# A change to a kernel

A Trainium2 kernel in raw Bass. Each change is traced through the code before it is run; then its result is given, and at the end why.

## The inputs

From the reference program:

~~~python
D_MODEL = 1024
BATCH = 1
SEQ = 512
DEPTH = 1
DEC_BATCH = 8
DEC_SEQ = 4
PAST_LEN = 256
PAGE_SIZE = 128
HEAD_DIM = 64
H_A = 4
DSA_PAIRS = ((128, 1), (512, 4), (2048, 16))
H_B_GROUP = 2
H_B = H_B_GROUP * len(DSA_PAIRS)
H_C = 6
W_A = H_A * HEAD_DIM
W_B = H_B * HEAD_DIM
W_C = H_C * HEAD_DIM
N_BRANCH = 3
MLSTM_CHUNK = 64
FORGET_BIAS = 3.0
MOBA_BLOCK = 256
MOBA_TOPK = 3
MOBA_QCHUNK = 64
REL_BUCKETS = 32
REL_MAX_DIST = 2048
D_FF = ((8 * D_MODEL + 3 * 256 - 1) // (3 * 256)) * 256
SPLIT_SIZES = (W_A, W_A, W_A, W_A, H_A, H_A, W_B, W_B, W_B, W_C, W_C, W_C, N_BRANCH * D_MODEL)
N_IN = sum(SPLIT_SIZES)
SPLIT_IDX = [int(i) for i in np.cumsum(SPLIT_SIZES)[:-1]]
EPS = 1e-6
kernel_name = 'hybrid_mlstm_dilated_moba_decoder_step'
~~~

The reference program's inputs, by name, type and shape:

~~~text
x_prompt: float32 [1, 512, 1024]
x_sample: float32 [8, 4, 1024]
state_mlstm_C: float32 [1, 8, 4, 64, 64]
state_mlstm_n: float32 [1, 8, 4, 64]
state_mlstm_m: float32 [1, 8, 4]
cache_dsa_kv1: float32 [1, 8, 128, 2, 2, 64]
cache_dsa_kv2: float32 [1, 8, 256, 2, 2, 64]
cache_dsa_kv3: float32 [1, 8, 256, 2, 2, 64]
cache_moba_k: float32 [1, 20, 128, 6, 64]
cache_moba_v: float32 [1, 20, 128, 6, 64]
page_table: int32 [8, 2]
norm_mix: float32 [1, 1024]
w_in: float32 [1, 1024, 6408]
b_if: float32 [1, 8]
mlstm_gain: float32 [1, 256]
rel_bias: float32 [32, 12]
w_br_a: float32 [1, 256, 1024]
w_br_b: float32 [1, 384, 1024]
w_br_c: float32 [1, 384, 1024]
w_out: float32 [1, 1024, 1024]
norm_ffn: float32 [1, 1024]
w_gate_up: float32 [1, 1024, 5632]
w_down: float32 [1, 2816, 1024]
norm_final: float32 [1024]
~~~

## The kernel

This version passes the check below. Parts that the changes do not touch are left out, as marked.

~~~python
from contextlib import ExitStack
import numpy as np
import concourse.bass as bass
from concourse import mybir
ALU = mybir.AluOpType
ACT = mybir.ActivationFunctionType
AXX = mybir.AxisListType.X
F32 = mybir.dt.float32
F32R = mybir.dt.float32r
P = 128
D = 1024
KD = D // P
TP, NB, TB = 512, 8, 4
TS = NB * TB
T = TP + TS
HALF = (256, T - 256)
NT = TP // P
# ... lines 18 to 46 left out
C_ID, C_CM, C_SM, C_BM, C_NM = 0, 128, 256, 288, 296
# ... lines 48 to 74 left out
        self.eng, self.sem, self.n = eng, sem, 0
# ... lines 76 to 81 left out
    def then(self, ins):
        self.do(ins)
        self.sync()
# ... lines 85 to 94 left out
def build(nc, I, O, X):
    with ExitStack() as ctx:
# ... lines 97 to 101 left out
        def sem(name):
            if name not in sems:
                sems[name] = ctx.enter_context(nc.semaphore(name))
            return sems[name]
# ... lines 106 to 117 left out
        ident = con[:, C_ID:C_ID + P]
        rowc = keep("rowc", [HA, R_W])
        vecs = keep("vecs", [P, 26])
        ones = keep("ones", [P, P])
        eps = keep("eps", [P, 1])
        one = keep("one", [P, 1])
        spare = keep("spare", [P, 1])
        rstd = keep("rstd", [P, T])
        ssq = keep("ssq", [P, T])
        xT = keep("xT", [P, KD, T])
        h_hi = keep("h_hi", [P, KD, T], F32R)
        h_lo = keep("h_lo", [P, KD, T], F32R)
# ... lines 130 to 159 left out
        Sc = Map(a_s)("Sc", [P, 5, TP])
        PTs = m("PTs", [P, 2, TP])
        mx = m("mx", [P, 4])
# ... lines 163 to 169 stand in the diff
        vrow = m("vrow", [26, P])
        m = Map(a_v, 15360)
        oh = m("oh", [33, 4, REV])
# ... lines 173 to 223 left out
        mg_hi = m("mg_hi", [P, KD, T], F32R)
        mt = m("mt", [P, 2, T])
        mg_lo = Map(a_q)("mg_lo", [P, KD, T], F32R)
# ... lines 227 to 232 left out
        acc = ctx.enter_context(nc.psum_tensor("acc", [P, 8, 512], F32))
        def two(ap, half):
            return ap[:, HALF[0] * half:HALF[0] + HALF[1] * half]
        w_in, w_gu, w_dn, w_out = I["w_in"][0], I["w_gate_up"][0], I["w_down"][0], I["w_out"][0]
        def rows(w, k0, k1, c0, n):
# ... lines 238 to 243 left out
        loads.append(([(0, 0, rows(w_in, 0, KD, 1024, 32)), (0, 32, rows(w_in, 0, KD, 1028, 96))], P))
        blocks.append((0, KD, P, 0))
        for c in list(range(0, 1024, 256)) + list(range(N_QKV, N_GATE, 256)):
            add_load([(0, 0, rows(w_in, 0, KD, c, 256))], KD)
# ... lines 248 to 282 left out
        holder, before = {}, {}
# ... lines 284 to 318 left out
        def load_weights(sp, n):
            parts, ncol = loads[n]
            if n >= 3:
                sp.wait_ge(w_lo_done, last_block[n - 3] + 1)
            for k0, c0, src in parts:
                k, mcol = src.shape[1], src.shape[2]
                dst = raw[:, n % 3, k0 * ncol:(k0 + k) * ncol].rearrange("p (k n) -> p k n", n=ncol)
                sp.dma_start(dst[:, :, c0:c0 + mcol], src).then_inc(w_loaded[n % 3], 16)
        def split_hi(act, w):
# ... lines 328 to 331 left out
            nc.scalar.activation(split_block(w_hi, w), raw_block(w), ACT.Copy).then_inc(w_hi_done, 1)
        def split_lo(dve, w):
            dve.wait_ge(w_hi_done, w + 1)
            nc.vector.tensor_tensor(split_block(w_lo, w), raw_block(w), split_block(w_hi, w).bitcast(F32),
                                    ALU.subtract).then_inc(w_lo_done, 1)
        def products(pe, side, w, x_hi, x_lo, kx=0, part=None, late=False):
# ... lines 338 to 363 left out
        turns = [w for w, (n, _) in enumerate(kinds) if n[0] in "kv"]
        k_stores = [t for t, w in enumerate(turns) if kinds[w][0] in ("kb", "kc")]
        v_turns = [t for t, w in enumerate(turns) if kinds[w][0][0] == "v"]
# ... lines 367 to 370 left out
        caches = (I["cache_dsa_kv1"], I["cache_dsa_kv2"], I["cache_dsa_kv3"])
# ... lines 372 to 410 left out
        for u, (i, heads) in enumerate(units):
# ... lines 412 to 435 left out
        for n, (_, q) in enumerate(ring_order):
            ring_count.append((ring_count[n - 4] if n >= 4 else 0) + (16 if q < 3 else 256))
        def ring_tiles(what, q):
            n = ring_order.index((what, q))
# ... lines 440 to 446 stand in the diff
            def _(sp):
                def beside():
                    yield 2.6
                    sp.wait_ge(sem("rstd_done"), 2)
                    for h in range(HA):
                        p = par(h)
                        sp.dma_start(C0n[p:p + HD, :, h // 2, 0:HD], I["state_mlstm_C"][0, :, h].rearrange("b k v -> k b v")).then_inc(sem("st_in"), 16)
                        sp.dma_start(C0n[p:p + HD, :, h // 2, HD], I["state_mlstm_n"][0, :, h].rearrange("b k -> k b"),
# ... lines 455 to 461 left out
                    pages = [sp.value_load(I["page_table"][n // 2:n // 2 + 1, n % 2:n % 2 + 1], min_val=0, max_val=19)
                             for n in range(16)]
                    when = (0.4, 0.41, 0.42, 0.43, 1.5, 1.95, 2.4, 2.85, 3.3, 3.6, 4.75, 5.0)
                    for n, time in enumerate(when):
# ... lines 466 to 482 left out
                        else:
                            cache = I["cache_moba_k"] if what == "k" else I["cache_moba_v"]
                            for m, page in enumerate(pages):
                                src = cache[0, bass.ds(page, 1)].rearrange("o p h d -> p (o h d)")
                                sp.dma_start(ring[n % 4][:, m, :], src[:, P * (q - 3):P * (q - 2)]).then_inc(ring_in[n % 4], 16)
                        if n == 3:
                            sp.wait_ge(sem("rev_out"), 16)
                            for head in range(HEADS):
# ... lines 491 to 493 left out
                                src = bass.AP(X["rev"].tensor, REV * head + TP - 1 - w,
                                              [[4 * HEADS * REV, NB], [HEADS * REV - 1, TB], [1, w + TB]])
                                sp.dma_start(S4[r0:r0 + TS, q, 2 * P - w:2 * P + TB], src
# ... lines 497 to 516 stand in the diff
                             allow_slow_non_contiguous=True).then_inc(sem("row_in"), 16)
                sp.dma_start(scan[:, :, :], X["scan"]).then_inc(sem("row_in"), 16)
                sp.dma_start(rowc[:, :], X["rowc"]).then_inc(sem("row_in"), 16)
                sp.dma_start(oh[:, :, :], X["oh"]).then_inc(sem("oh_in"), 16)
                sp.dma_start(rb[0:32, :], I["rel_bias"]).then_inc(sem("oh_in"), 16)
                for n in range(2, len(loads)):
                    if n >= 3:
                        side.until(last_block[n - 3])
                    load_weights(sp, n)
# ... lines 526 to 533 left out
                sp.wait_ge(sem("y_stored"), 16 * (NT + 1))
            @blk.gpsimd
            def _(pool):
                st = Steps(pool, sem("pool_step"))
# ... lines 538 to 543 stand in the diff
                nc.gpsimd.memset(rb[32:33, :], 1.0).then_inc(sem("rb_one"), 1)
                pool.wait_ge(sem("rb_one"), 1)
# ... lines 546 to 561 stand in the diff
                nc.gpsimd.memset(QpA[:, :, :, :], 0.0).then_inc(sem("qpa_zero"), 1)
                pool.wait_ge(sem("qpa_zero"), 1)
                nc.gpsimd.memset(hA[:, NT], 0.0).then_inc(sem("ha_zero"), 1)
                pool.wait_ge(sem("tab_ev"), 8)
# ... lines 566 to 570 left out
                pool.dma_start(X["rev"], X["tab"].broadcast_to([P, HEADS * REV])).then_inc(sem("rev_out"), 16)
# ... lines 572 to 607 left out
                nc.gpsimd.nop().then_inc(sem("qpad_zero"), 1)
# ... lines 609 to 611 left out
                nc.gpsimd.nop().then_inc(sem("qs_zero"), 1)
                pool.wait_ge(sem("o_mm"), len(segs))
                st.then(nc.gpsimd.memset(S4[0:HD, 0, 0:P], NEG))
                nc.gpsimd.nop().then_inc(sem("s4_low"), 1)
                for k in range(KD):
# ... lines 617 to 619 left out
                    nc.gpsimd.nop().then_inc(sem("mg_done"), 1)
# ... lines 621 to 625 left out
                    pool.wait_ge(sem(f"st_stored{b}"), 16 * HA)
            @blk.tensor
            def _(pe):
# ... lines 629 to 634 stand in the diff
                        out = acc[:, 6, P * i:P * i + n] if i < NT else acc[:, 7, 64:64 + TS]
                        nc.tensor.matmul(out, ones[0:n, :], diag[0:n, i, 0:n], start=True, stop=True).then_inc(sem("rstd_mm"), 1)
                def bias_rows():
# ... lines 638 to 641 left out
                    for n, kind in enumerate((1, 2, 3, 0)):
# ... lines 643 to 650 left out
                def turn():
                    for t, w in enumerate(turns):
# ... lines 653 to 657 left out
                        for i in range(NT):
                            ins = nc.tensor.transpose(acc[:, 2, P * i:P * (i + 1)], src[:, P * i:P * (i + 1)], ident)
# ... lines 660 to 662 left out
                        nc.tensor.transpose(acc[0:TS, 2, 0:P], src[:, TP:T], ident).then_inc(sem("tok_tr"), 1)
                def mlstm():
                    yield 3.45
                    pe.wait_ge(sem("rows_done"), 2)
                    for i in range(NT):
                        nc.tensor.transpose(acc[:, 3, HA * i:HA * (i + 1)], rA[:, P * i:P * (i + 1)], ident[0:HA, 0:HA])
                        nc.tensor.transpose(acc[:, 3, 16 + HA * i:16 + HA * (i + 1)], m_row[:, P * i:P * (i + 1)], ident[0:HA, 0:HA])
                    nc.tensor.transpose(acc[0:TS, 3, 32:36], rA[:, TP:T], ident[0:HA, 0:HA])
                    nc.tensor.transpose(acc[0:TS, 3, 36:40], m_row[:, TP:T], ident[0:HA, 0:HA])
                    pe.wait_ge(sem("tails_done"), 1)
                    nc.tensor.transpose(acc[0:TS, 3, 40:44], tails[:, 0:TS], ident[0:HA, 0:HA])
                    nc.tensor.transpose(acc[0:TS, 3, 44:48], tails[:, TS:2 * TS], ident[0:HA, 0:HA]).then_inc(sem("bytok_tr"), 1)
# ... lines 675 to 814 left out
                def sample():
# ... lines 816 to 822 left out
                    def turn_k(n):
# ... lines 824 to 829 left out
                        for c in range(NC4[q]):
                            ins = nc.tensor.transpose(acc[:, 6 + n % 2, P * c:P * (c + 1)], tiles[:, NC4[q] * b + c, :], ident)
# ... lines 832 to 848 left out
                def second_norm():
                    yield n_wout + 0.6
                    pe.wait_ge(sem("ssq2_done"), KD)
                    for half in range(2):
                        ins = nc.tensor.matmul(acc[:, 6 + half, 0:HALF[half]], ones[:, :], two(ssq, half), start=True, stop=True)
                    ins.then_inc(sem("ssq_mm"), 1)
                def sample_outputs():
                    yield T_SA + T_P
                    pe.wait_ge(sem("p4"), 1)
                    for c in range(6):
                        ins = nc.tensor.transpose(acc[:, 3 + c // 4, P * (c % 4):P * (c % 4 + 1)],
                                                  S4[:, c // 2, P * (c % 2):P * (c % 2 + 1)], ident)
                    for g in range(3):
                        ins = nc.tensor.transpose(acc[0:TS, 5, P * g:P * (g + 1)], S4[:, g, 2 * P:2 * P + TS], ident)
# ... lines 863 to 871 left out
                    for m, q in enumerate(Q_ORDER):
                        tiles, done, count = ring_tiles("v", q)
                        half, g = divmod(q, 3)
                        for b in range(NB):
# ... lines 876 to 879 left out
                            for c in range(NC4[q]):
                                p4 = PT4[:, g, 2 - NC4[q] + c, HD * half:HD * (half + 1)].rearrange("p (h n) -> p h n", h=2)
                                ins = nc.tensor.matmul(out, tiles[:, NC4[q] * b + c, :], p4[:, :, TB * b:TB * (b + 1)],
# ... lines 883 to 908 stand in the diff
                        return lambda half, k: pe.wait_ge(sem("mg_lo_done"), k + 1)
                    if w == n_wout:
                        return lambda half, k: pe.wait_ge(sem("h2_lo_done"), k + 1)
# ... lines 912 to 914 left out
                for w in range(n_all):
# ... lines 916 to 922 left out
                    else:
                        products(pe, side, w, h_hi, h_lo, part=tile_split(w), late=w == n_wout)
                pe.wait_ge(sem("ssq3_done"), KD - 1)
                pe.wait_ge(acc_ev, n_sum)
                for i in range(NT + 1):
                    n = P if i < NT else TS
                    nc.tensor.matmul(acc[0:n, 7, i:i + 1], ssq[:, P * i:P * i + n], ones[:, 0:1], start=True, stop=False)
                    if i == 0:
                        pe.wait_ge(sem("sq3_done"), KD)
                    ins = nc.tensor.matmul(acc[0:n, 7, i:i + 1], sq[:, (KD - 1) % 2, P * i:P * i + n], ones[:, 0:1],
                                           start=False, stop=True)
                ins.then_inc(sem("rt_mm"), 1)
                pe.wait_ge(sem("xg_done"), KD)
                for i in range(NT + 1):
# ... lines 937 to 940 left out
                    for k in range(KD):
                        ins = nc.tensor.transpose(acc[0:n, 2 * (i % 3) + k // 4, P * (k % 4):P * (k % 4 + 1)],
                                                  xT[:, k, P * i:P * i + n], ident)
                    ins.then_inc(sem("y_tr"), 1)
            @blk.scalar
            def _(act):
# ... lines 947 to 956 stand in the diff
                    nc.scalar.copy(rstd[:, 0:TP], acc[:, 6, :]).then_inc(sem("rstd_done"), 1)
                    nc.scalar.copy(rstd[:, TP:T], acc[:, 7, 64:64 + TS]).then_inc(sem("rstd_done"), 1)
                def bias_rows():
                    for n, kind in enumerate((1, 2, 3, 0)):
# ... lines 961 to 963 left out
                        nc.scalar.copy(tab[0:m, n, 0:512], acc[0:m, b, 0:512]).then_inc(sem("tab_ev"), 1)
                        nc.scalar.copy(tab[0:m, n, 512:REV], acc[0:m, b + 1, 0:REV - 512]).then_inc(sem("tab_ev"), 1)
                def turn():
                    yield 4
                    act.wait_ge(sem("va_one"), 1)
                    for t, w in enumerate(turns):
# ... lines 970 to 984 left out
                        nc.scalar.copy(pr, src).then_inc(sem("tok_done"), 1)
                        yield w + 1 + 13 / 16
                        act.wait_ge(sem("tok_tr"), 2 * t + 2)
                        nc.scalar.copy(sa, ssrc).then_inc(sem("tok_done"), 1)
                def mlstm():
# ... lines 990 to 992 left out
                    nc.scalar.activation(rB[:, :], rB[:, :], ACT.Ln, bias=one[0:HA, :]).then_inc(sem("ln_done"), 1)
# ... lines 994 to 998 left out
                    a.then(nc.scalar.copy(by_tok[:, 0:32], acc[:, 3, 0:32]))
                    a.then(nc.scalar.copy(by_tok[0:TS, 32:48], acc[0:TS, 3, 32:48]))
                    a.then(nc.scalar.activation(e_m[:, 0:16], by_tok[:, 16:32], ACT.Exp, scale=-1.0))
                    nc.scalar.activation(e_m[0:TS, 16:20], by_tok[0:TS, 36:40], ACT.Exp, scale=-1.0).then_inc(sem("bytok_done"), 1)
                    for h in range(HA):
                        yield 4.1 + 0.2 * h
                        act.wait_ge(sem("g_mm"), h + 1)
                        nc.scalar.copy(G[:, h, :], acc[:, 4 + h, :]).then_inc(sem("g_ev"), 1)
# ... lines 1007 to 1009 left out
                    for u in range(HA * NT):
                        h, i = divmod(u, NT)
                        if i == 0:
# ... lines 1013 to 1018 left out
                            nc.scalar.copy(zp[p:p + HD, h % 2, :], kT[p:p + HD, h // 2, 0:TP]).then_inc(sem("zp_in"), 1)
# ... lines 1020 to 1037 left out
                    nc.scalar.activation(rs[:, :], rs[:, :], ACT.Sqrt, bias=eps[:, :], scale=1.0 / HD).then_inc(sem("rs_std"), 1)
                def exps(u):
# ... lines 1040 to 1043 left out
                    nc.scalar.activation(s, s, ACT.Exp, bias=mx[:, u % 4:u % 4 + 1],
                                         accum_out=dn[:, u % 4:u % 4 + 1]).then_inc(sem("e_done"), 1)
# ... lines 1046 to 1060 left out
                def turned(n):
# ... lines 1062 to 1066 left out
                    nc.scalar.copy(PTs[:, n % 2, 0:w], acc[:, 6, 0:w]).then_inc(sem("pt_ev"), 1)
# ... lines 1068 to 1096 left out
                def gates():
                    for w in range(n_proj, n_merge):
                        if info[w][0] == "gate":
# ... lines 1100 to 1102 left out
                            nc.scalar.activation(gs[j % 2][:, r, :], gs[j % 2][:, r, :], ACT.Tanh, scale=0.5).then_inc(sem("g_tanh"), 1)
                def sample():
                    for n in range(6 * NB):
# ... lines 1106 to 1110 left out
                        nc.scalar.copy(KTs[:, n % 2, 0:w], acc[:, 6 + n % 2, 0:w]).then_inc(sem("kt_ev"), 1)
                def sample_softmax():
                    for g in range(3):
                        yield T_SA + T_P - 0.3 + 0.05 * g
                        act.wait_ge(sem("mx4"), 1)
                        nc.scalar.activation(S4[:, g, :], S4[:, g, :], ACT.Exp, bias=mx4[:, g:g + 1],
                                             accum_out=dn4[:, g:g + 1]).then_inc(sem("e4"), 1)
                    yield T_SA + T_P + 0.1
                    act.wait_ge(sem("pt4"), 1)
                    nc.scalar.copy(PT4[:, 0:2, :, :].rearrange("p g c n -> p (g c n)"), acc[:, 3, :]).then_inc(sem("pt4_ev"), 1)
                def merge():
                    yield n_proj + 11.6
                    act.wait_ge(sem("o4"), 6)
                    for k in range(8):
# ... lines 1125 to 1127 left out
                        nc.scalar.copy(y_hi[:, k, :], qT[:, k, :]).then_inc(sem("y_hi_done"), 1)
                    for w in range(n_proj, n_merge):
                        if info[w][0] == "br":
# ... lines 1131 to 1133 left out
                            nc.scalar.activation(mg_hi[:, k, :], mt[:, 0, :], ACT.Copy, scale=0.5).then_inc(sem("mg_hi_done"), 1)
                    for k in range(KD):
                        yield n_merge + k + 1.03
                        act.wait_ge(acc_ev, sum_at[n_merge + k] + 2)
                        nc.scalar.activation(h_hi[:, k, :], xT[:, k, :], ACT.Copy, scale=vecs[:, 8 + k:9 + k]).then_inc(sem("h2_hi_done"), 1)
                        if k >= 2:
                            act.wait_ge(sem("ssq2_done"), k - 1)
                        nc.scalar.activation(sq[:, k % 2, :], xT[:, k, :], ACT.Square).then_inc(sem("sq2_done"), 1)
                def feed():
                    yield n_wout + 0.7
                    act.wait_ge(sem("ssq_mm"), 1)
                    for half in range(2):
                        nc.scalar.activation(two(rstd, half), acc[:, 6 + half, 0:HALF[half]], ACT.Sqrt, bias=eps[:, :],
                                             scale=1.0 / D).then_inc(sem("std_done"), 1)
                    for w in range(n_wout, n_gu):
# ... lines 1149 to 1155 left out
                        else:
                            k = 2 * j + r - 2
                            act.wait_ge(sem("s_done"), k + 1)
                            nc.scalar.copy(s_hi[:, k, :], gx[:, r - 2, :]).then_inc(sem("s_hi_done"), 1)
                    nc.scalar.activation(spare[:, :], one[:, :], ACT.Sqrt)
                    for k in range(KD):
                        w = n_gu + 6 * (k // 2) + 4 + k % 2
                        yield w + 1.1
                        act.wait_ge(acc_ev, sum_at[w - 4] + 2)
                        if k >= 2:
# ... lines 1166 to 1185 stand in the diff
                    if w + 1 < n_all:
                        split_hi(act, w + 1)
                side.until(n_all + 2)
                act.wait_ge(sem("rt_mm"), 1)
                act.wait_ge(sem("rt_set"), 1)
                nc.scalar.activation(rt[:, 0:NT], acc[:, 7, 0:NT], ACT.Sqrt, bias=eps[:, :], scale=1.0 / D).then_inc(sem("rt_std"), 1)
                nc.scalar.activation(rt[0:TS, NT:NT + 1], acc[0:TS, 7, NT:NT + 1], ACT.Sqrt, bias=eps[0:TS, :],
                                     scale=1.0 / D).then_inc(sem("rt_std"), 1)
                act.wait_ge(sem("rt_done"), 1)
                for i in range(NT + 1):
                    n = P if i < NT else TS
                    act.wait_ge(sem("y_tr"), i + 1)
                    nc.scalar.activation(o_st[0:n, i, 0:512], acc[0:n, 2 * (i % 3), :], ACT.Copy, scale=rt[0:n, i:i + 1]).then_inc(sem("y_left"), 1)
            @blk.vector
            def _(dve):
                v = Steps(dve, sem("dve_step"))
                def evac(w, half):
                    if w < n_proj:
# ... lines 1204 to 1207 left out
                        if name == "if":
                            v.do(nc.vector.tensor_tensor(two(i_row, half), src[0:HA], r[0:HA], ALU.mult))
                            v.then(nc.vector.tensor_tensor(two(f_row, half), src[32:32 + HA], r[32:32 + HA], ALU.mult))
                            nc.vector.nop().then_inc(acc_ev, 1)
# ... lines 1212 to 1225 left out
                        if name in ("ka", "qb", "qc"):
                            nc.vector.scalar_tensor_tensor(two(dst, half), src, SCALE, r, ALU.mult, ALU.mult).then_inc(acc_ev, 1)
                        else:
                            nc.vector.tensor_tensor(two(dst, half), src, r, ALU.mult).then_inc(acc_ev, 1)
                    elif w < n_merge and info[w][0] == "gate":
# ... lines 1231 to 1240 left out
                        nc.vector.tensor_tensor(two(gs[j % 2][:, r, :], half), src, two(rstd, half), ALU.mult).then_inc(acc_ev, 1)
                    elif w < n_merge:
                        k = info[w][1]
                        g, n = gs[(k // 2) % 2], k % 2
                        for c in ((0,) if half == 0 else (1, 2)):
# ... lines 1246 to 1250 left out
                            for hf in range(2):
                                idx, src, ready = summed(w, 2 * c + hf)
                                dve.wait_ge(mm_done, ready)
                                nc.vector.scalar_tensor_tensor(two(gated_part(k, c), hf), two(g[:, 2 * c + n, :], hf), 1.0, src,
                                                               ALU.add, ALU.mult).then_inc(acc_ev, 1)
                            dve.wait_ge(acc_ev, summed(w, 2 * c + 1)[0] + 1)
                            nc.vector.nop().then_inc(sem("gated"), 1)
                    elif w < n_wout:
# ... lines 1259 to 1261 left out
                        nc.vector.tensor_tensor(two(xT[:, k, :], half), src, two(xT[:, k, :], half), ALU.add).then_inc(acc_ev, 1)
                        if half == 1:
                            dve.wait_ge(sem("h2_hi_done"), k + 1)
                            nc.vector.scalar_tensor_tensor(h_lo[:, k, :], xT[:, k, :], vecs[:, 8 + k:9 + k],
                                                           h_hi[:, k, :].bitcast(F32), ALU.mult, ALU.subtract).then_inc(sem("h2_lo_done"), 1)
                            add_squares(k, "sq2_done", "ssq2_done")
                    elif w < n_gu:
# ... lines 1269 to 1280 left out
                        nc.vector.tensor_tensor(two(dst, half), src, two(rstd, half), ALU.mult).then_inc(acc_ev, 1)
                        if half == 1 and r >= 2:
                            dve.wait_ge(acc_ev, idx + 1)
                            v.then(nc.vector.tensor_tensor(gx[:, r - 2, :], gx[:, r - 2, :], sg[:, r - 2, :], ALU.mult))
                            nc.vector.nop().then_inc(sem("s_done"), 1)
                    else:
# ... lines 1287 to 1292 left out
                        nc.vector.tensor_tensor(two(xT[:, k, :], half), src, two(xT[:, k, :], half), ALU.add).then_inc(acc_ev, 1)
# ... lines 1294 to 1302 left out
                def feed():
                    for k in range(KF):
                        yield n_wout + 4 * (k // 2) + 3 + k % 2 + 0.26
                        dve.wait_ge(sem("s_hi_done"), k + 1)
                        nc.vector.tensor_tensor(s_lo[:, k, :], gx[:, k % 2, :], s_hi[:, k, :].bitcast(F32),
                                                ALU.subtract).then_inc(sem("s_lo_done"), 1)
                def merge():
                    for k in range(8):
                        yield n_proj + (11.75 if k < 4 else 12.02)
                        dve.wait_ge(sem("y_hi_done"), k + 1)
                        nc.vector.tensor_tensor(y_lo[:, k, :], qT[:, k, :], y_hi[:, k, :].bitcast(F32), ALU.subtract).then_inc(sem("y_lo_done"), 1)
                    for w in range(n_proj, n_merge):
                        if info[w][0] == "br":
# ... lines 1316 to 1318 left out
                            nc.vector.scalar_tensor_tensor(mg_lo[:, k, :], mt[:, 0, :], 0.5, mg_hi[:, k, :].bitcast(F32),
                                                           ALU.mult, ALU.subtract).then_inc(sem("mg_lo_done"), 1)
                def rstd_rows():
# ... lines 1322 to 1324 left out
                    for i in range(NT + 1):
                        nc.vector.tensor_scalar(diag[:, i, :], ident, ssx[:, i:i + 1], None, ALU.mult).then_inc(sem("diag_done"), 1)
                    dve.wait_ge(sem("rstd_done"), 2)
                def mlstm():
# ... lines 1329 to 1334 left out
                    nc.vector.nop().then_inc(sem("f_ready"), 1)
# ... lines 1336 to 1347 left out
                    nc.vector.nop().then_inc(sem("rows_done"), 1)
# ... lines 1349 to 1356 left out
                    nc.vector.nop().then_inc(sem("rows_done"), 1)
# ... lines 1358 to 1363 left out
                    nc.vector.nop().then_inc(sem("ws_arg"), 1)
# ... lines 1365 to 1389 left out
                    for h in range(HA):
# ... lines 1391 to 1393 left out
                        for i in range(NT):
# ... lines 1395 to 1398 left out
                            if i == 0:
                                if h >= 1:
                                    dve.wait_ge(sem("a_o"), h)
                                nc.vector.tensor_tensor(kw[:, 0:NT, :], ka_tok[:, 0:NT, HD * h:HD * (h + 1)],
                                                        ws[:, h:16:HA].unsqueeze(2).broadcast_to([P, NT, HD]), ALU.mult).then_inc(sem("kw_done"), 1)
# ... lines 1404 to 1406 left out
                            nc.vector.tensor_tensor(PT[:, A_OFF[i]:A_OFF[i] + n], acc[:, 3 + u % 3, 0:n],
                                                    W[:, u % 2, 0:n], ALU.mult).then_inc(sem("pt_done"), 1)
# ... lines 1409 to 1418 left out
                    nc.vector.nop().then_inc(sem("qp_done"), 1)
# ... lines 1420 to 1433 left out
                    nc.vector.tensor_tensor(SPT, acc[0:TS, 4, 0:HA * TS], Swt, ALU.mult).then_inc(sem("spt_done"), 1)
# ... lines 1435 to 1448 left out
                    nc.vector.nop().then_inc(sem("oa_read"), 1)
# ... lines 1450 to 1452 left out
                    for h in range(HA):
# ... lines 1454 to 1459 left out
                        nc.vector.nop().then_inc(sem("vb_done"), 1)
# ... lines 1461 to 1469 left out
                        nc.vector.nop().then_inc(sem("cn_done"), 1)
# ... lines 1471 to 1475 left out
                    nc.vector.nop().then_inc(sem("rs_arg"), 1)
# ... lines 1477 to 1480 left out
                    nc.vector.nop().then_inc(sem("hn_done"), 1)
                    yield T_MS + 5.02
                    dve.wait_ge(sem("oa_done"), 1)
                    for pr in range(2):
                        dve.wait_ge(sem("ya_tr"), pr + 1)
                        for b, c0, c1 in ((3 + 2 * pr, 0, TP), (4 + 2 * pr, TP, T)):
                            nc.vector.scalar_tensor_tensor(qT[:, pr, c0:c1], acc[:, b, 0:c1 - c0], vecs[:, 24 + pr:25 + pr],
                                                           oaT[:, pr, c0:c1], ALU.mult, ALU.mult).then_inc(sem("ya_done"), 1)
# ... lines 1489 to 1513 left out
                def normal(u):
                    dve.wait_ge(sem("e_done"), u + 1)
                    v.then(nc.vector.reciprocal(dn[:, u % 4:u % 4 + 1], dn[:, u % 4:u % 4 + 1]))
                    nc.vector.tensor_scalar(scores_in(u), scores_in(u), dn[:, u % 4:u % 4 + 1], None,
                                            ALU.mult).then_inc(sem("p_done"), 1)
# ... lines 1519 to 1550 left out
                def sample():
# ... lines 1552 to 1561 left out
                    nc.vector.nop().then_inc(sem("q4"), 1)
# ... lines 1563 to 1568 left out
                    v.then(nc.vector.tensor_tensor(new, acc[:, 2, 0:3 * TS].rearrange("p (g n) -> p g n", n=TS),
                                                   con[:, C_NM:C_NM + TS].unsqueeze(1).broadcast_to([P, 3, TS]), ALU.add))
                    v.then(nc.vector.tensor_tensor(new.rearrange("p g (b t) -> p g b t", t=TB), new.rearrange("p g (b t) -> p g b t", t=TB),
                                                   nb4[:, :, :].unsqueeze(2).broadcast_to([P, 3, NB, TB]), ALU.add))
                def queries():
                    for m, q in enumerate(Q_ORDER):
# ... lines 1575 to 1588 left out
                        nc.vector.nop().then_inc(sem("qpad_done"), 1)
                def sample_softmax():
# ... lines 1591 to 1596 left out
                    v.then(nc.vector.tensor_copy(mx4[0:HD, 0:3], mx4[0:HD, 3:4].broadcast_to([HD, 3])))
                    v.then(nc.vector.tensor_scalar(mx4[:, 0:3], mx4[:, 0:3], -1.0, None, ALU.mult))
                    nc.vector.nop().then_inc(sem("mx4"), 1)
# ... lines 1600 to 1602 left out
                    v.then(nc.vector.tensor_copy(dn4[0:HD, 0:3], dn4[0:HD, 3:4].broadcast_to([HD, 3])))
                    v.then(nc.vector.reciprocal(dn4[:, 0:3], dn4[:, 0:3]))
                    nc.vector.tensor_tensor(S4[:, :, :], S4[:, :, :], dn4[:, 0:3].unsqueeze(2).broadcast_to([P, 3, 2 * P + TS]),
                                            ALU.mult).then_inc(sem("p4"), 1)
                def sample_collect():
# ... lines 1608 to 1612 left out
                    dve.wait_ge(sem("o4"), 6)
                    for h in range(2):
                        p = HD * h
                        nc.vector.tensor_copy(qT[p:p + HD, 2:8, TP:T],
# ... lines 1617 to 1646 stand in the diff
                    if w + 1 < n_all:
                        split_lo(dve, w + 1)
                    side.until(w + 0.5)
                    evac(w, 0)
# ... lines 1651 to 1657 left out
                for i in range(NT + 1):
                    n = P if i < NT else TS
                    dve.wait_ge(sem("y_tr"), i + 1)
                    nc.vector.tensor_scalar(o_st[0:n, i, 512:D], acc[0:n, 2 * (i % 3) + 1, :], rt[0:n, i:i + 1], None,
                                            ALU.mult).then_inc(sem("y_right"), 1)
# ... lines 1663 to 1669 left out
def kernel(**inputs):
# ... lines 1671 to 1674 left out
    arrays.update(con=wide_constants(), rowc=row_constants(), scan=scan_constants(), oh=bias_selectors())
    aps = {name: nc.dram_tensor("in_" + name, a.shape, mybir.dt.from_np(a.dtype), kind="ExternalInput").ap()
           for name, a in arrays.items()}
    outs = [nc.dram_tensor(f"out_{i}", shape, F32, kind="ExternalOutput").ap()
            for i, shape in enumerate(OUT_SHAPES)]
# ... lines 1680 to 1684 left out
~~~

## The check

Each version is built for the chip and then run in the instruction-level simulator with its race detector on. The run must end, and the outputs must be finite and agree with the reference within bounds. A version can fail by a data race, a semaphore race, a deadlock, NaN or inf, wrong values, a read of memory that it has not written, or a refusal by the build. The simulator fills memory that was never written with NaN and refuses most reads of bytes that still belong to an earlier tile.

## Change 1, to the kernel above

~~~diff
--- before.py
+++ after.py
@@ -163,7 +163,7 @@
         dn = m("dn", [P, 4])
         m = Map(a_a)
         x_tok = m("x_tok", [P, NT + 1, D])
-        xg = m("xg", [P, 2, KD, P])
+        xg = m("xg", [P, KD, TS])
         xsq = m("xsq", [P, D])
         diag = m("diag", [P, NT + 1, P])
         ssx = m("ssx", [P, NT + 1])
@@ -440,7 +440,12 @@
             return ring[n % 4], ring_in[n % 4], ring_count[n]
         def gated_part(k, c):
             return mt[:, c, :] if c < 2 else sq[:, k % 2, :]
-        x_order = (0, 1, NT, 2, 3)
+        HB = HALF[0]
+        def x_bank(k, half):
+            return acc[:, 4 * half + k // 2, HB * (k % 2):HB * (k % 2 + 1)]
+        def x_pair(b):
+            return (xT[:, 2 * (b % 4):2 * (b % 4) + 2, HB * (b // 4):HB * (b // 4 + 1)],
+                    acc[:, b, :].rearrange("p (k n) -> p k n", n=HB))
         A_OFF = (0, 512, 896, 1152)
         with nc.Block() as blk:
             @blk.sync
@@ -497,20 +502,15 @@
                                              ).then_inc(sem("mask_in"), 16)
                 side = Side(beside())
                 sp.dma_start(con[:, C_ID:C_ID + P], X["con"][:, C_ID:C_ID + P]).then_inc(sem("con_in"), 16)
-                sp.dma_start(vrow[0:8, :], I["norm_mix"].rearrange("o (k p) -> (o k) p", p=P)).then_inc(sem("vec_in"), 16)
                 for i in (0, 1, NT, 2, 3):
                     if i < NT:
                         sp.dma_start(x_tok[:, i, :], I["x_prompt"][0, P * i:P * (i + 1), :]).then_inc(sem(f"x_in{i}"), 16)
                     else:
                         sp.dma_start(x_tok[0:TS, i, :], I["x_sample"].rearrange("b t d -> (b t) d")).then_inc(sem(f"x_in{i}"), 16)
-                    if i == 0:
-                        sp.dma_start(vrow[8:16, :], I["norm_ffn"].rearrange("o (k p) -> (o k) p", p=P)).then_inc(sem("vec_in"), 16)
-                        sp.dma_start(vrow[16:24, :], I["norm_final"].rearrange("(k p) -> k p", p=P)).then_inc(sem("vec_in"), 16)
-                        sp.dma_start(vrow[24:26, :], I["mlstm_gain"].rearrange("o (k p) -> (o k) p", p=P)).then_inc(sem("vec_in"), 16)
                     if i == 1:
                         load_weights(sp, 0)
+                load_weights(sp, 1)
                 sp.dma_start(con[:, P:C_W], X["con"][:, P:C_W]).then_inc(sem("masks_in"), 16)
-                load_weights(sp, 1)
                 sp.dma_start(bif[:, :], I["b_if"].rearrange("o (c h) -> (o h) c", c=2),
                              allow_slow_non_contiguous=True).then_inc(sem("row_in"), 16)
                 sp.dma_start(m0_row[:, :], I["state_mlstm_m"].rearrange("o b h -> (o h) b"),
@@ -538,6 +538,7 @@
                 st.then(nc.gpsimd.memset(ones[:, :], 1.0))
                 st.then(nc.gpsimd.memset(eps[:, :], EPS))
                 st.then(nc.gpsimd.memset(one[:, :], 1.0))
+                nc.gpsimd.nop().then_inc(sem("one_set"), 1)
                 st.then(nc.gpsimd.memset(zp[HD:P, 0, :], 0.0))
                 st.then(nc.gpsimd.memset(zp[0:HD, 1, :], 0.0))
                 nc.gpsimd.nop().then_inc(sem("zp_zero"), 1)
@@ -546,16 +547,11 @@
                 nc.gpsimd.memset(ssx[:, :], 1.0).then_inc(sem("ssx_set"), 1)
                 pool.wait_ge(sem("ssx_set"), 1)
                 pool.wait_ge(sem("vecs_done"), 1)
-                for m, i in enumerate(x_order):
-                    n = P if i < NT else TS
-                    pool.wait_ge(sem("x_ev"), m + 1)
-                    if m >= 2:
-                        pool.wait_ge(sem("h_lo_done"), m - 1)
-                    nc.gpsimd.tensor_tensor(xg[:, m % 2, :, 0:n], xT[:, :, P * i:P * i + n],
-                                            vecs[:, 0:KD].unsqueeze(2).broadcast_to([P, KD, n]), ALU.mult).then_inc(sem("xg_made"), 1)
-                    pool.wait_ge(sem("xg_made"), m + 1)
-                pool.wait_ge(sem("x_tr"), NT + 1)
-                pool.wait_ge(sem("h_lo_done"), NT + 1)
+                pool.wait_ge(sem("xs_ev"), 1)
+                nc.gpsimd.tensor_tensor(xg[:, :, :], xT[:, :, TP:T], vecs[:, 0:KD].unsqueeze(2).broadcast_to([P, KD, TS]),
+                                        ALU.mult).then_inc(sem("xg_made"), 1)
+                pool.wait_ge(sem("xs_lo"), 1)
+                pool.wait_ge(sem("x_tr"), 8)
                 pool.wait_ge(sem("rstd_done"), 2)
                 nc.gpsimd.memset(va_tok[:, :, :, HD:HD + 1], 1.0).then_inc(sem("va_one"), 1)
                 pool.wait_ge(sem("va_one"), 1)
@@ -629,6 +625,8 @@
                 def rstd_rows():
                     yield 1.5
                     pe.wait_ge(sem("ssx_set"), 1)
+                    pe.wait_ge(sem("xt_dve"), 6)
+                    pe.wait_ge(sem("xt_act"), 2)
                     for i in range(NT + 1):
                         n = P if i < NT else TS
                         pe.wait_ge(sem("diag_done"), i + 1)
@@ -883,26 +881,40 @@
                                                        start=False, stop=m == 5 and b == NB - 1 and c == NC4[q] - 1,
                                                        skip_group_check=True)
                         ins.then_inc(sem("o4"), 1)
-                def x_turned(n):
-                    i = x_order[n]
-                    rows = P if i < NT else TS
+                def x_turned(i, ks):
                     pe.wait_ge(sem(f"x_in{i}"), 16)
-                    if n >= 2:
-                        pe.wait_ge(sem("x_ev"), n - 1)
-                    for k in range(KD):
-                        ins = nc.tensor.transpose(acc[:, 2 + 2 * (n % 2) + k // 4, P * (k % 4):P * (k % 4) + rows],
-                                                  x_tok[0:rows, i, P * k:P * (k + 1)], ident[0:rows, 0:rows])
-                    ins.then_inc(sem("x_tr"), 1)
+                    for k in ks:
+                        ins = nc.tensor.transpose(x_bank(k, i // 2)[:, P * (i % 2):P * (i % 2 + 1)],
+                                                  x_tok[:, i, P * k:P * (k + 1)], ident)
+                        if i % 2 and k % 2:
+                            ins.then_inc(sem("x_tr"), 1)
                 pe.wait_ge(sem("con_in"), 16)
-                x_turned(0)
                 pe.wait_ge(sem("vec_in"), 64)
                 nc.tensor.transpose(acc[:, 7, 0:26], vrow[:, :], ident[0:26, 0:26]).then_inc(sem("v_tr"), 1)
-                for n in range(1, NT + 1):
-                    x_turned(n)
+                x_turned(0, range(KD))
+                x_turned(1, range(KD))
+                pe.wait_ge(sem("vecs_done"), 1)
+                pe.wait_ge(sem(f"x_in{NT}"), 16)
+                for k in range(KD):
+                    ins = nc.tensor.transpose(acc[:, 7, TS * k:TS * (k + 1)], x_tok[0:TS, NT, P * k:P * (k + 1)],
+                                              ident[0:TS, 0:TS])
+                ins.then_inc(sem("xs_tr"), 1)
+                x_turned(2, range(KD - 2))
+                pe.wait_ge(sem("xs_ev"), 1)
+                x_turned(2, range(KD - 2, KD))
+                x_turned(3, range(KD))
                 side = Side(rstd_rows(), bias_rows(), turn(), mlstm(), attention(), sample(), sample_outputs(), second_norm())
+                def first_tile(half, k):
+                    if k == 0:
+                        pe.wait_ge(sem("xt_dve"), 1 + half)
+                        if half:
+                            pe.wait_ge(sem("xs_lo"), 1)
+                    pe.wait_ge(sem("h_lo_done"), KD * half + k + 1)
                 def tile_split(w):
                     if w == 0:
-                        return lambda half, k: pe.wait_ge(sem("h_lo_done"), HALF[0] // P if half == 0 else NT + 1)
+                        return first_tile
+                    if w == 1:
+                        return lambda half, k: k or pe.wait_ge(sem("xt_dve"), 3 + half)
                     if info.get(w, ("",))[0] == "br":
                         return lambda half, k: pe.wait_ge(sem("y_lo_done"), k + 1)
                     if w == n_merge:
@@ -947,10 +959,9 @@
                 a = Steps(act, sem("act_step"))
                 def rstd_rows():
                     yield 0.1
-                    act.wait_ge(sem("ssx_set"), 1)
-                    for i in range(NT + 1):
-                        n = P if i < NT else TS
-                        a.then(nc.scalar.activation(xsq[0:n, :], x_tok[0:n, i, :], ACT.Square, accum_out=ssx[0:n, i:i + 1]))
+                    for b in (4, 5):
+                        nc.scalar.copy(*x_pair(b)).then_inc(sem("xt_act"), 1)
+                    squares(3), squares(NT)
                     nc.scalar.activation(ssx[:, :], ssx[:, :], ACT.Sqrt, bias=eps[:, :], scale=1.0 / D).then_inc(sem("std_done"), 1)
                     yield 1.3
                     act.wait_ge(sem("rstd_mm"), NT + 1)
@@ -1166,20 +1177,32 @@
                             act.wait_ge(sem("ssq3_done"), k - 1)
                         nc.scalar.activation(sq[:, k % 2, :], xT[:, k, :], ACT.Square).then_inc(sem("sq3_done"), 1)
                         nc.scalar.activation(xT[:, k, :], xT[:, k, :], ACT.Copy, scale=vecs[:, 16 + k:17 + k]).then_inc(sem("xg_done"), 1)
+                def squares(i):
+                    n = P if i < NT else TS
+                    act.wait_ge(sem(f"x_in{i}"), 16)
+                    a.then(nc.scalar.activation(xsq[0:n, :], x_tok[0:n, i, :], ACT.Square, accum_out=ssx[0:n, i:i + 1]))
+                def x_hi(half):
+                    for k in range(KD):
+                        act.wait_ge(sem("x_tr"), 4 * half + k // 2 + 1)
+                        nc.scalar.activation(h_hi[:, k, HB * half:HB * (half + 1)], x_bank(k, half), ACT.Copy,
+                                             scale=vecs[:, k:k + 1]).then_inc(sem("h_hi_done"), 1)
+                act.dma_start(vrow[0:8, :], I["norm_mix"].rearrange("o (k p) -> (o k) p", p=P)).then_inc(sem("vec_in"), 16)
+                act.dma_start(vrow[8:16, :], I["norm_ffn"].rearrange("o (k p) -> (o k) p", p=P)).then_inc(sem("vec_in"), 16)
+                act.dma_start(vrow[16:24, :], I["norm_final"].rearrange("(k p) -> k p", p=P)).then_inc(sem("vec_in"), 16)
+                act.dma_start(vrow[24:26, :], I["mlstm_gain"].rearrange("o (k p) -> (o k) p", p=P)).then_inc(sem("vec_in"), 16)
+                act.wait_ge(sem("one_set"), 1)
+                nc.scalar.activation(spare[:, :], one[:, :], ACT.Sqrt)
                 act.wait_ge(sem("v_tr"), 1)
                 nc.scalar.copy(vecs[:, :], acc[:, 7, 0:26]).then_inc(sem("vecs_done"), 1)
-                def x_copied(m):
-                    i = x_order[m]
-                    n = P if i < NT else TS
-                    act.wait_ge(sem("x_tr"), m + 1)
-                    b = 2 + 2 * (m % 2)
-                    nc.scalar.copy(xT[:, :, P * i:P * i + n].rearrange("p (b k) n -> p b k n", b=2),
-                                   acc[:, b:b + 2, :].rearrange("p b (k n) -> p b k n", n=P)[:, :, :, 0:n]).then_inc(sem("x_ev"), 1)
-                x_copied(0)
-                x_copied(1)
+                act.wait_ge(sem("ssx_set"), 1)
+                squares(0)
+                act.wait_ge(sem("vecs_done"), 1)
+                x_hi(0)
+                act.wait_ge(sem("xs_tr"), 1)
+                nc.scalar.copy(xT[:, :, TP:T], acc[:, 7, 0:KD * TS].rearrange("p (k n) -> p k n", n=TS)).then_inc(sem("xs_ev"), 1)
                 split_hi(act, 0)
-                for m in range(2, NT + 1):
-                    x_copied(m)
+                squares(1), squares(2)
+                x_hi(1)
                 side = Side(rstd_rows(), bias_rows(), turn(), mlstm(), attention(), gates(), sample(), sample_softmax(), merge(), feed())
                 for w in range(n_all):
                     side.until(w + 0.05)
@@ -1617,30 +1640,30 @@
                                               acc[p:p + HD, 7, 0:6 * HD].rearrange("p (q n) -> p q n", n=HD)[:, :, TS * h:TS * (h + 1)]
                                               ).then_inc(sem("y4"), 1)
                 dve.wait_ge(sem("vecs_done"), 1)
-                def x_hi(m):
-                    i = x_order[m]
-                    n = P if i < NT else TS
-                    dve.wait_ge(sem("x_ev"), m + 1)
-                    nc.vector.tensor_tensor(h_hi[:, :, P * i:P * i + n], xT[:, :, P * i:P * i + n],
-                                            vecs[:, 0:KD].unsqueeze(2).broadcast_to([P, KD, n]), ALU.mult).then_inc(sem("h_hi_done"), 1)
-                def x_lo(m):
-                    i = x_order[m]
-                    n = P if i < NT else TS
-                    dve.wait_ge(sem("h_hi_done"), m + 1)
-                    dve.wait_ge(sem("xg_made"), m + 1)
-                    nc.vector.tensor_tensor(h_lo[:, :, P * i:P * i + n], xg[:, m % 2, :, 0:n], h_hi[:, :, P * i:P * i + n].bitcast(F32),
-                                            ALU.subtract).then_inc(sem("h_lo_done"), 1)
-                x_hi(0)
-                x_hi(1)
+                def x_lo(half):
+                    for k in range(KD):
+                        dve.wait_ge(sem("h_hi_done"), KD * half + k + 1)
+                        sl = slice(HB * half, HB * (half + 1))
+                        nc.vector.scalar_tensor_tensor(h_lo[:, k, sl], x_bank(k, half), vecs[:, k:k + 1],
+                                                       h_hi[:, k, sl].bitcast(F32), ALU.mult, ALU.subtract).then_inc(sem("h_lo_done"), 1)
+                def x_kept(b):
+                    nc.vector.tensor_copy(*x_pair(b)).then_inc(sem("xt_dve"), 1)
                 x_lo(0)
+                x_kept(0)
+                dve.wait_ge(sem("xs_ev"), 1)
+                nc.vector.tensor_tensor(h_hi[:, :, TP:T], xT[:, :, TP:T], vecs[:, 0:KD].unsqueeze(2).broadcast_to([P, KD, TS]),
+                                        ALU.mult).then_inc(sem("xs_hi"), 1)
+                split_lo(dve, 0)
+                x_kept(1)
+                dve.wait_ge(sem("xg_made"), 1)
+                dve.wait_ge(sem("xs_hi"), 1)
+                nc.vector.tensor_tensor(h_lo[:, :, TP:T], xg[:, :, :], h_hi[:, :, TP:T].bitcast(F32),
+                                        ALU.subtract).then_inc(sem("xs_lo"), 1)
+                x_kept(2)
+                x_kept(3)
                 x_lo(1)
-                split_lo(dve, 0)
-                x_hi(2)
-                x_hi(3)
-                x_lo(2)
-                x_hi(4)
-                x_lo(3)
-                x_lo(4)
+                x_kept(6)
+                x_kept(7)
                 side = Side(rstd_rows(), mlstm(), attention(), sample(), queries(), sample_softmax(), sample_collect(), merge(), feed())
                 for w in range(n_all):
                     side.until(w + 0.25)
~~~

### Trace

1. Hunks in order.
 - `xg` shrinks from [P,2,KD,P] to [P,KD,TS], so `xsq`, `diag`, `ssx` and `vrow` move down in `a_a`.
 - `x_order` gives way to `x_bank` (PSUM bank 4*half+k//2, 256 columns) and `x_pair`.
 - SP loses the four `vrow` loads, and `load_weights(sp, 1)` moves up.
 - Pool gains `one_set`, and its xg loop becomes one product for the 32 sample columns.
 - PE `rstd_rows` gains waits on `xt_dve` and `xt_act`.
 - The PE transposes go to banks 0-7, and `tile_split` is new for w 0 and 1.
 - ACT `rstd_rows` copies banks 4 and 5 and takes two squares. The ACT prologue issues the `vrow` DMAs and runs `x_hi`.
 - The DVE prologue runs `x_lo`, `x_kept` and the sample split.

2. Are shapes and indices consistent? HB = 256 and HALF = (256, 288). `x_bank(0,0)` is bank 0 columns 0:256, `x_bank(3,0)` is bank 1 columns 256:512, and `x_bank(7,1)` is bank 7 columns 256:512. Tile i writes 128 columns at 128*(i%2) of half i//2, so tiles 0 and 1 fill half 0 and tiles 2 and 3 fill half 1. `x_pair(6)` is `xT[:, 4:6, 256:512]` with bank 6, which holds k = 4, 5 of half 1. DVE keeps 0, 1, 2, 3, 6, 7 and ACT keeps 4, 5. The sample copy fills TP:T. All of xT is written.

3. `x_tr` counts: the increment fires when i and k are both odd. Tile 1 gives 1..4 at k = 1, 3, 5, 7, and tile 3 gives 5..8. ACT waits for `4 * half + k // 2 + 1`: k=0 half 0 needs 1, k=7 half 0 needs 4, k=4 half 1 needs 7, k=7 half 1 needs 8. Each value means that the whole bank is written by both tiles, since PE matmuls complete in program order.

4. Does bank 7 carry three lives safely? The `vrow` transpose writes columns 0:26, ACT copies it and raises `vecs_done`, and PE waits for that before the sample transposes (0:256). ACT's copy raises `xs_ev`. `x_turned(2, range(KD - 2))` touches only banks 4-6, and k = 6, 7 come after `pe.wait_ge(sem("xs_ev"), 1)`. No PE write meets a reader there.

5. PE matmuls against the parked x. `first_tile` waits at k=0 for `xt_dve` 1 or 2, and w=1 for 3 or 4. Those are the copies of banks 0, 1, 2, 3 in the DVE order. The accumulation banks of `products` lie in left-out lines; the waits fit w=0 on banks 0, 1 and w=1 on 2, 3. DVE `x_lo(0)` reads of bank 0 precede `x_kept(0)` on DVE, a strict FIFO queue, and ACT's reads precede through `h_hi_done`. PE `rstd_rows` writes banks 6 and 7 only after `xt_dve` 6 and `xt_act` 2, so all eight banks are free.

6. Are h_hi and h_lo complete before use? Half 0, k waits `h_lo_done` k+1; half 1 waits 8+k+1, up to 16, and k=0 also waits `xs_lo`. `xs_lo` follows `xs_hi` and `xg_made`. Column range 256:544 is covered by `x_lo(1)` and the sample part. h_hi follows because each h_lo waits for its h_hi.

7. Two readers in one bank. ACT `x_hi` k=0 raises `h_hi_done` 1, and DVE then reads bank 0 columns 0:256 while ACT goes on to k=1, bank 0 columns 256:512. Nothing orders these. The Trainium skill's PSUM page counts reads by ScalarE and VectorE in one bank and quadrant as a collision on silicon. The same pattern returns in half 1, and ACT's `x_pair(4)` copy is not ordered against DVE's `x_lo(1)` read of bank 4. No write takes part, so as a data race it needs a detector that judges read against read. Whether the simulator's one does is not shown. This remains open.

8. Deadlock? PE: `vec_in`, v_tr, tiles 0 and 1, `vecs_done`, sample, tile 2, `xs_ev`, tile 3. ACT: `one_set`, v_tr, `vecs_done`, `ssx_set`, square 0, `x_hi(0)` on tiles 0 and 1, `xs_tr`, `xs_ev`, split_hi 0, squares 1 and 2, `x_hi(1)`. DVE: `x_lo(0)`, kept 0, `xs_ev`, split_lo 0 (its w_hi comes after xs_ev on ACT), kept 1, `xg_made` from Pool on `xs_ev`, then `x_lo(1)`. PE reaches tile 3 before any w=0 wait, so `x_hi(1)` gets `x_tr` 8. At PE 1.5, `xt_act` 2 comes from the ACT side step 0.1, which needs only finished work, and `xt_dve` 6 precedes DVE's side. No cycle appears.

9. Statistics: squares run for 0, 1, 2, 3 and NT, each waits `x_in` and passes through `a.then`, so `xsq` reuse and `ssx` are ordered; the Sqrt over `ssx` follows. `ssx_set` is waited before square 0. `squares` is defined after the generator, but the generator body runs only once `Side` drives it, past the definition.

10. Vector constants: four ACT DMAs add 16 each to `vec_in`, and PE waits for the full 64, so no partial count is trusted. ACT waits `vecs_done` before scaling; DVE and Pool wait for it too. The early `spare` Sqrt reads `one`, which `one_set` covers after `st.then`.

11. Reuse of `a_a`: Pool's `va_tok` memset waits `xs_lo` (xg read), `x_tr` 8 (PE done with x_tok, sample included since issued earlier) and `rstd_done` 2 (squares, diag). The arrays shrank, so space is no issue. Whether a left-out line still names `x_ev` or an old `h_lo_done` count cannot be seen; the shown users are all replaced.

12. Operand legality: `scalar_tensor_tensor` in `x_lo` has one PSUM tensor input and one in SBUF; ACT reads PSUM and writes SBUF; Pool touches only SBUF. ACT may issue a DMA. Values: h_hi is the rounded x*g and h_lo the remainder of the same product, as before.

13. Weighing: counts, banks against PE writes, coverage and progress all close. The riskiest new access is the w=0 matmul into a bank that still holds x, closed by `pe.wait_ge(sem("xt_dve"), 1 + half)`. The remaining risk is the unordered ACT and DVE reads of one bank in step 7, which would show as B if reads alone count. The forecast is a pass, with B next.

Verdict before the run: it passes the check (chance of passing: 66 in 100).

### Result

The version failed with a data race.

~~~text
PsumBankConflict: PSUM bank conflict (core 0): DVE READ(acc) and the earlier Activation READ(acc) both use PSUM bank 0, partitions 0-31, and nothing orders them: the earlier instruction is Activation instruction #9 and engine DVE is only synchronized with Activation instructions through #8.
Prior Instruction I-9832 : ACT Activation wait:S[x_tr]>=1 out=[dt.float32r@h_hi_59_set+544:[[4352, 128], [1, 256]]] in=[dt.float32@acc_set+256:[[4096, 128], [1, 256]], 0, dt.float32@vecs_51_set+1:[[26, 128], [1, 1]], 0] func=ActivationFunctionType.Copy  update:S[h_hi_done]++1
Current Instruction I-11159 : DVE TensorScalarPtr wait:S[h_hi_done]>=1 out=[dt.float32r@h_lo_60_set:[[4352, 128], [1, 256]]] in=[dt.float32@acc_set:[[4096, 128], [1, 256]], dt.float32@vecs_51_set:[[26, 128], [1, 1]], dt.float32@h_hi_59_set:[[4352, 128], [1, 256]]] op0=AluOpType.mult reverse0=False op1=AluOpType.subtract reverse1=False apply_transpose=False is_tensor_scalar_addr=False is_scalar_tensor_tensor=True is_tensor_tensor_scan=False negate_second_output=False  update:S[h_lo_done]++1
~~~

## Trying a fix

Step 7 already found this fault. I-9832 is ACT's `x_hi(0)` at k=1, `acc_set+256`; I-11159 is DVE's `x_lo(0)` at k=0, `acc_set`, waiting only for `h_hi_done` 1. Step 7's second pair, `x_pair(4)` against `x_lo(1)`, needs mending too, with bank 5 likewise.

~~~diff
--- before.py
+++ after.py
@@ -961,4 +961,5 @@
                     yield 0.1
                     for b in (4, 5):
+                        act.wait_ge(sem("h_lo_done"), KD + 2 * (b - 3))
                         nc.scalar.copy(*x_pair(b)).then_inc(sem("xt_act"), 1)
                     squares(3), squares(NT)
@@ -1643,5 +1644,5 @@
                 def x_lo(half):
                     for k in range(KD):
-                        dve.wait_ge(sem("h_hi_done"), KD * half + k + 1)
+                        dve.wait_ge(sem("h_hi_done"), KD * half + 2 * (k // 2) + 2)
                         sl = slice(HB * half, HB * (half + 1))
                         nc.vector.scalar_tensor_tensor(h_lo[:, k, sl], x_bank(k, half), vecs[:, k:k + 1],
~~~

DVE now starts on a bank only after both of ACT's scaled reads: counts 2, 4, 6, 8, then 10 to 16. ACT copies banks 4 and 5 after `h_lo_done` 10 and 12, when DVE has left them. The new waits close no cycle, because `x_hi(1)` precedes ACT's copies and `x_lo(1)` needs nothing later from ACT. The remaining risk is a second fault hidden by the first, chiefly the banks in the left-out lines of `products` and `bias_rows`. Chance of passing: 83 in 100.

The patched version passed the check.

The run confirms that both waits together satisfy the check; it was not run on a chip. The second hunk, in `x_lo`, cures the reported fault with real ordering. It gives up the overlap of `x_lo` on a bank's first block with ACT's read of its second. The first hunk, ACT's wait on `h_lo_done`, follows from the same rule at banks 4 and 5, but no run tested the version without it, so the run does not prove it was needed.

## Why change 1 failed

The deciding rule is that two engines in one PSUM bank and quadrant at the same time collide even if both only read, at whatever columns. The message reports a breach of it and the Trainium skill's PSUM page states it. The page reports a collision error (status 1004) and mostly wrong data for colliding readers, so on a chip the results would be at risk whenever the reads overlap. Before the change DVE's prologue took its x products from `xT` and `xg` in SBUF.

The trace in hindsight. Step 7 found the exact pair, said "Nothing orders these" and cited the skill's rule. It then set this aside with "No write takes part" and asked whether the detector judges read against read. The check's list of failures names data races and does not say whether reads alone count, but the skill counts reads against reads. That rule was reason enough to forecast a fault.

Step 13 carried the error on by forecasting a pass and naming the w=0 matmul as the riskiest access, which `first_tile` guards. The riskiest was the read in `x_lo`, guarded by a count of one block where the bank holds two.

Step 7's further site, `x_pair(4)` against `x_lo(1)`, also lacks an order in the printed code, and bank 5 with `x_pair(5)` belongs to it. The patched version orders each with `act.wait_ge(sem("h_lo_done"), KD + 2 * (b - 3))`. The recounted `x_tr`, `xt_dve` and `h_lo_done` numbers in steps 3, 5 and 6 hold.

To carry over. When a change brings two of TensorE, ScalarE and VectorE to one PSUM bank and quadrant, check that every access of the one is ordered before or after every access of the other there, whatever the columns; an unordered read against a read is already a fault.
